# Rework of the small RMS-norm vector operations in the front, and reordering of the output-phase preparation (row sums, held stores, deferred adds, norm sums) in a hybrid attention/pool kernel

A Trainium2 kernel in Tile, reviewed for correctness before it was run.

## The reference

~~~python
import jax, jax.numpy as jnp
from jax import lax
import numpy as np
D_MODEL = 1024
BATCH = 1
SEQ = 2048
DEPTH = 1
DEC_BATCH = 1
DEC_SEQ = 64
PAST_LEN = 4096
CHUNK = 64
QBLK = 128
SB_HEADS = 8
SB_HEAD_DIM = 128
SB_WIDTH = SB_HEADS * SB_HEAD_DIM
POOL_WINDOWS = (2, 4, 8, 16)
POOL_GROUPS = len(POOL_WINDOWS)
POOL_WIDTH = D_MODEL
POOL_GROUP_DIM = POOL_WIDTH // POOL_GROUPS
POOL_BUF = max(POOL_WINDOWS) - 1
IN_COLS = 4 * SB_WIDTH + 2 * POOL_WIDTH + 2 * D_MODEL
EPS = 1e-6
kernel_name = "stickbreak_pool_gated_hybrid_step"
def rmsnorm(x, g):
    xf = x.astype(jnp.float32)
    y = xf * lax.rsqrt(jnp.mean(xf * xf, axis=-1, keepdims=True) + EPS)
    return (y * g.astype(jnp.float32)).astype(x.dtype)
def split_proj(h, w_in):
    z = h @ w_in
    offs = np.cumsum([SB_WIDTH] * 4 + [POOL_WIDTH] * 2).tolist()
    q, k, v, ga, u, gb, mg = jnp.split(z, offs, axis=-1)
    b, t = h.shape[0], h.shape[1]
    hs = (b, t, SB_HEADS, SB_HEAD_DIM)
    return q.reshape(hs), k.reshape(hs), v.reshape(hs), ga, u, gb, mg
def stick_breaking(q, k, v, q_start):
    b, tq = q.shape[0], q.shape[1]
    tk = k.shape[1]
    z = jnp.einsum('bqhd,bkhd->bhqk', q, k,
                   preferred_element_type=jnp.float32) * (SB_HEAD_DIM ** -0.5)
    qpos = q_start + jnp.arange(tq)
    kpos = jnp.arange(tk)
    mask = kpos[None, :] < qpos[:, None]
    log_beta = jax.nn.log_sigmoid(z)
    log_1m = jnp.where(mask, log_beta - z, 0.0)
    after = lax.cumsum(log_1m, axis=3, reverse=True) - log_1m
    a = jnp.where(mask, jnp.exp(log_beta + after), 0.0)
    out = jnp.einsum('bhqk,bkhd->bqhd', a, v.astype(jnp.float32))
    return out.astype(q.dtype).reshape(b, tq, SB_WIDTH)
def multi_scale_pool(u, buf, pos_start, w_pool, pool_scale):
    b, t = u.shape[0], u.shape[1]
    ext = jnp.concatenate([buf.astype(u.dtype), u], axis=1).astype(jnp.float32)
    cs = jnp.cumsum(ext, axis=1)
    cs = jnp.concatenate([jnp.zeros_like(cs[:, :1]), cs], axis=1)
    pos = pos_start + jnp.arange(t)
    uf = u.astype(jnp.float32)
    outs = []
    for g, w in enumerate(POOL_WINDOWS):
        sl = slice(g * POOL_GROUP_DIM, (g + 1) * POOL_GROUP_DIM)
        hi = cs[:, POOL_BUF + 1:POOL_BUF + 1 + t, sl]
        lo = cs[:, POOL_BUF + 1 - w:POOL_BUF + 1 - w + t, sl]
        cnt = jnp.minimum(pos + 1, w).astype(jnp.float32)[None, :, None]
        outs.append((hi - lo) / cnt - uf[..., sl])
    p = jnp.concatenate(outs, axis=-1).astype(u.dtype)
    p = jnp.einsum('btgc,gcd->btgd', p.reshape(b, t, POOL_GROUPS, POOL_GROUP_DIM), w_pool)
    return p.reshape(b, t, POOL_WIDTH) * pool_scale
def merge_out(x, att, ga, pb, gb, mg, w_br_a, w_br_b, w_out):
    y_a = (att * jax.nn.silu(ga)) @ w_br_a
    y_b = (pb * jax.nn.silu(gb)) @ w_br_b
    gate = jax.nn.sigmoid(mg)
    m = gate[..., :D_MODEL] * y_a + gate[..., D_MODEL:] * y_b
    return x + m @ w_out
def setup_inputs(seed: int = 0) -> dict:
    key = jax.random.key(seed)
    ks = jax.random.split(key, 13)
    f = jnp.float32
    nrm = lambda k, s, sc: jax.random.normal(k, s, f) * sc
    return {
        "x_prompt": nrm(ks[0], (BATCH, SEQ, D_MODEL), 1.0),
        "x_sample": nrm(ks[1], (DEC_BATCH, DEC_SEQ, D_MODEL), 1.0),
        "cache_k": nrm(ks[2], (DEPTH, DEC_BATCH, PAST_LEN, SB_HEADS, SB_HEAD_DIM), 1.0),
        "cache_v": nrm(ks[3], (DEPTH, DEC_BATCH, PAST_LEN, SB_HEADS, SB_HEAD_DIM), 1.0),
        "state_pool": nrm(ks[4], (DEPTH, DEC_BATCH, POOL_BUF, POOL_WIDTH), 1.0),
        "norm_g": 1.0 + nrm(ks[5], (DEPTH, D_MODEL), 0.05),
        "w_in": nrm(ks[6], (DEPTH, D_MODEL, IN_COLS), D_MODEL ** -0.5),
        "w_pool": nrm(ks[7], (DEPTH, POOL_GROUPS, POOL_GROUP_DIM, POOL_GROUP_DIM), POOL_GROUP_DIM ** -0.5),
        "pool_scale": 1.0 + nrm(ks[8], (DEPTH, POOL_WIDTH), 0.1),
        "w_br_a": nrm(ks[9], (DEPTH, SB_WIDTH, D_MODEL), SB_WIDTH ** -0.5),
        "w_br_b": nrm(ks[10], (DEPTH, POOL_WIDTH, D_MODEL), POOL_WIDTH ** -0.5),
        "w_out": nrm(ks[11], (DEPTH, D_MODEL, D_MODEL), D_MODEL ** -0.5),
        "final_g": 1.0 + nrm(ks[12], (D_MODEL,), 0.05),
    }
def reference(x_prompt, x_sample, cache_k, cache_v, state_pool, norm_g, w_in, w_pool,
              pool_scale, w_br_a, w_br_b, w_out, final_g):
    xp, xs = x_prompt, x_sample
    past_len = cache_k.shape[2]
    kp_l, vp_l, pp_l, ks_l, vs_l, ps_l = [], [], [], [], [], []
    for l in range(DEPTH):
        h = rmsnorm(xp, norm_g[l])
        q, k, v, ga, u, gb, mg = split_proj(h, w_in[l])
        n_blk = xp.shape[1] // QBLK
        att = jnp.concatenate(
            [stick_breaking(q[:, i * QBLK:(i + 1) * QBLK], k[:, :(i + 1) * QBLK],
                            v[:, :(i + 1) * QBLK], i * QBLK) for i in range(n_blk)], axis=1)
        zero_buf = jnp.zeros((xp.shape[0], POOL_BUF, POOL_WIDTH), u.dtype)
        pb = multi_scale_pool(u, zero_buf, 0, w_pool[l], pool_scale[l])
        xp = merge_out(xp, att, ga, pb, gb, mg, w_br_a[l], w_br_b[l], w_out[l])
        kp_l.append(k)
        vp_l.append(v)
        pp_l.append(u[:, -POOL_BUF:])
        h = rmsnorm(xs, norm_g[l])
        q, k, v, ga, u, gb, mg = split_proj(h, w_in[l])
        k_all = jnp.concatenate([cache_k[l].astype(k.dtype), k], axis=1)
        v_all = jnp.concatenate([cache_v[l].astype(v.dtype), v], axis=1)
        att = stick_breaking(q, k_all, v_all, past_len)
        buf = state_pool[l].astype(u.dtype)
        pb = multi_scale_pool(u, buf, past_len, w_pool[l], pool_scale[l])
        xs = merge_out(xs, att, ga, pb, gb, mg, w_br_a[l], w_br_b[l], w_out[l])
        ks_l.append(k)
        vs_l.append(v)
        ps_l.append(jnp.concatenate([buf, u], axis=1)[:, -POOL_BUF:])
    y_prompt = rmsnorm(xp, final_g)
    y_sample = rmsnorm(xs, final_g)
    return (y_prompt, y_sample, jnp.stack(kp_l), jnp.stack(vp_l), jnp.stack(pp_l),
            jnp.stack(ks_l), jnp.stack(vs_l), jnp.stack(ps_l))
_drawn_inputs = setup_inputs
def setup_inputs(seed=0):
    import zlib
    import numpy as np
    out = dict(_drawn_inputs(seed))
    spreads = {}
    factors = {'cache_k': 5.235}
    for name, (base, spread) in spreads.items():
        noise = np.random.default_rng([zlib.crc32(name.encode()), seed]).standard_normal(out[name].shape)
        drawn = base * np.exp(spread * noise) if base else spread * noise
        out[name] = __import__('jax').numpy.asarray(drawn.astype(out[name].dtype))
    for name, factor in factors.items():
        out[name] = (out[name] * factor).astype(out[name].dtype)
    return out
~~~

## The kernel before

This version passed the check below.

Parts that the change does not touch are left out, as marked.

~~~python
from contextlib import ExitStack
import concourse.bass as bass
import concourse.tile as tile
from concourse import bass_utils, mybir
from concourse.masks import make_identity
from concourse._compat import with_exitstack
F32 = mybir.dt.float32
F32R = mybir.dt.float32r
AF = mybir.ActivationFunctionType
ALU = mybir.AluOpType
PSUM = bass.MemoryType.PSUM
DRAM = bass.MemoryType.DRAM
P = 128
D = 1024
KT = D // P
H = 8
DH = 128
SEQ = 2048
DEC = 64
PAST = 4096
RA = SEQ // 2 + DEC
RB = SEQ // 2
R = SEQ + DEC
WINDOWS = (2, 4, 8, 16)
BUF = 15
EPS = 1e-6
SCALE = DH ** -0.5
NEG = -1e30
OFF_Q, OFF_K, OFF_V, OFF_GA, OFF_U, OFF_GB, OFF_M = (i * 1024 for i in range(7))
GROUPS_A = ((0, 512), (512, 256), (768, 320))
GROUPS_B = ((0, 512), (512, 512))
FINE_A = ((0, 256), (256, 256), (512, 256), (768, 320))
FINE_B = ((0, 256), (256, 256), (512, 256), (768, 256))
NR = 352
WFORMS = ("b11", "b21", "t2", "t1", "t3", "b22", "t4")
# ... lines 36 to 42 left out
):
# ... lines 44 to 50 left out
    dram = ctx.enter_context(tc.tile_pool(name="dram", bufs=1, space=DRAM))
    aT_d = dram.tile([D, R], F32, name="aT_d")
    bT_d = dram.tile([D, R], F32, name="bT_d")
    gb_d = dram.tile([D, R], F32, name="gb_d")
    sm_d = dram.tile([2 * D, R], F32, name="sm_d")
    mp_d = dram.tile([D, R], F32, name="mp_d")
    m_d = dram.tile([D, R], F32, name="m_d")
    tw_d = dram.tile([3, 4, D // 2, D // 2], F32, name="tw_d")
    const = ctx.enter_context(tc.tile_pool(name="const", bufs=1))
    ident = const.tile([P, P], F32, name="ident")
    make_identity(nc, ident)
    identr = const.tile([P, P], F32R, name="identr")
    rstd = const.tile([P, 17], F32, name="rstd")
    def split(hi, lo, src, eng=None):
        if eng == "v":
            nc.vector.tensor_copy(hi, src)
        else:
            nc.scalar.copy(hi, src)
        (nc.gpsimd if eng == "g" else nc.vector).tensor_tensor(lo, src, hi.bitcast(F32), op=ALU.subtract)
    def rsqrt_of_mean(out, ss, tmp):
        v = tmp[0]
        nc.vector.tensor_scalar(v, ss, 1.0 / D, EPS, op0=ALU.mult, op1=ALU.add)
        nc.scalar.activation(tmp[1], v, AF.Sqrt)
        nc.vector.reciprocal(out, tmp[1])
        nc.vector.tensor_tensor(tmp[1], out, out, op=ALU.mult)
        nc.vector.tensor_tensor(tmp[1], tmp[1], v, op=ALU.mult)
        nc.vector.tensor_scalar(tmp[1], tmp[1], -0.5, 1.5, op0=ALU.mult, op1=ALU.add)
        nc.vector.tensor_tensor(out, out, tmp[1], op=ALU.mult)
    def row_tile(half, i):
        if half == 0 and i == 8:
            return xs, DEC
        r0 = half * 1024 + i * P
# ... lines 83 to 93 left out
    def run(*gens):
        gens = [[g, t, 0.0] for g, t in gens if g is not None]
        while gens:
            g = min(gens, key=lambda x: x[2] / x[1])
# ... lines 98 to 116 left out
    with ExitStack() as front:
        pool = front.enter_context(tc.tile_pool(name="front", bufs=1, side="left"))
        psum = front.enter_context(tc.tile_pool(name="fpsum", bufs=2, space=PSUM))
        sidex = ExitStack()
        side = sidex.enter_context(tc.tile_pool(name="side", bufs=1, side="right"))
        attx = ExitStack()
        attp = attx.enter_context(tc.tile_pool(name="attp", bufs=1, side="right"))
        def stage(name):
            return side.tile([P, 528], F32, name=name, tag="st", bufs=4)
        def outgoing(name):
            return pool.tile([P, 512], F32, name=name, tag="out", bufs=3)
        mask2 = side.tile([P, DEC], F32R, name="mask2")
        ident2 = side.tile([P, DEC], F32, name="ident2")
        pscale = side.tile([P, KT], F32, name="pscale")
        icnt = side.tile([P, 16], F32, name="icnt")
        hist = side.tile([P, KT, BUF], F32, name="hist")
        shist = side.tile([P, KT, BUF], F32, name="shist")
        ss = pool.tile([P, 17], F32, name="ss")
        sq = [pool.tile([P, 17], F32, name=f"sq{i}") for i in range(2)]
        nc.vector.memset(ss, 1.0)
        nc.scalar.activation(sq[0], ss, AF.Sqrt)
        hhi = pool.tile([P, KT, RA], F32R, name="hhi")
        hlo = pool.tile([P, KT, RA], F32R, name="hlo")
        def square_sum(c, b, m, xt):
            jk = attp.tile([P, 528], F32, name="jk", tag="be", bufs=8)
            acc = pool.tile([P, 1], F32, name="acc", tag="acc", bufs=4)
            nc.scalar.activation(jk[0:m, 0:512], xt[0:m, 0:512], AF.Square,
                                 accum_out=ss[0:m, c:c + 1] if b == 0 else acc[0:m])
            if b == 1:
                nc.vector.tensor_tensor(ss[0:m, c:c + 1], ss[0:m, c:c + 1], acc[0:m], op=ALU.add)
        def root(c0, n):
            rsqrt_of_mean(rstd[:, c0:c0 + n], ss[:, c0:c0 + n], [t[:, c0:c0 + n] for t in sq])
        def load_x(half, i, b, t):
            src, m = row_tile(half, i)
            nc.sync.dma_start(t[0:m, 0:512], src[:, b * 512:(b + 1) * 512])
            return m
        def norm_gain():
            g = []
            for b in range(2):
                g.append(attp.tile([P, 528], F32, name="g_bc", tag="be", bufs=8))
                nc.sync.dma_start(g[b][:, 0:512], norm_g[0:1, b * 512:(b + 1) * 512].broadcast_to([P, 512]))
            return g
        def normalise(half, i, b, m, xt, gain):
            c = half * 9 + i
            x = xt[0:m, 0:512]
            if b and c > 1:
                nc.vector.tensor_scalar(x, x, rstd[0:m, c:c + 1], None, op0=ALU.mult)
                nc.gpsimd.tensor_tensor(x, x, gain[b][0:m, 0:512], op=ALU.mult)
            else:
                nc.vector.scalar_tensor_tensor(x, x, rstd[0:m, c:c + 1], gain[b][0:m, 0:512],
                                               op0=ALU.mult, op1=ALU.mult)
        def transposed_h(i, b, m, xt):
            tr = psum.tile([P, 512], F32, name="tr")
# ... lines 170 to 177 left out
        def prepare_x0(i0, i1):
            for i in range(i0, i1):
                m = DEC if i == 8 else P
                if 4 <= i < 8:
                    both = attp.tile([P, 2, 512], F32, name="xt2", tag="v", bufs=4)
                for b in range(2):
                    if i < 4:
                        xt = attp.tile([P, 512], F32, name="xt", tag=("khi", "klo")[b], bufs=4)
# ... lines 186 to 191 left out
                    x0[i, b] = xt
            if not gain0:
                gain0.extend(norm_gain())
            root(i0, i1 - i0)
# ... lines 196 to 210 left out
        def build_h1(i0, i1):
            gain = norm_gain()
            for i in range(i0, i1):
                for b in range(2):
                    xt = attp.tile([P, 528], F32, name="xb", tag="be", bufs=8)
# ... lines 216 to 218 left out
        def load_w(src, kts, width, eng=None):
            whi = pool.tile([P, kts, width], F32R, name="whi", tag="whi", bufs=2)
            wlo = pool.tile([P, kts, width], F32R, name="wlo", tag="wlo", bufs=2)
            sv = src.rearrange("(k p) c -> p k c", p=P)
            step = 512 // width
            for k in range(0, kts, step):
                raw = pool.tile([P, step, width], F32, name="raw", tag="raw", bufs=3)
# ... lines 226 to 228 left out
        def proj(groups, slabs, eng=None):
            ws = [load_w(win[:, col:col + P], KT, P, eng) for col, _ in slabs]
            for g, (c0, n) in enumerate(groups):
                for (whi, wlo), (_, evac) in zip(ws, slabs):
                    ps = psum.tile([P, 512], F32, name="pj")
# ... lines 234 to 245 left out
        def gate_evac(half, dst, row, silu):
            def evac(g, c0, n, ps):
                s = outgoing("sgm")
                nc.scalar.activation(s[:, 0:n], ps[:, 0:n], AF.Sigmoid)
                if silu:
                    nc.vector.tensor_tensor(s[:, 0:n], ps[:, 0:n], s[:, 0:n], op=ALU.mult)
                r0 = half * RA + c0
                nc.sync.dma_start(dst[row:row + P, r0:r0 + n], s[:, 0:n])
# ... lines 254 to 258 left out
        def pool_group(half, gi):
# ... lines 260 to 262 left out
            wraw = pool.tile([P, 2, 256], F32, name="wraw", tag="raw", bufs=3)
            nc.sync.dma_start(wraw, w_pool[0, gi].rearrange("(k p) c -> p k c", p=P))
            wphi = side.tile([P, 2, 256], F32R, name="wphi")
            wplo = side.tile([P, 2, 256], F32R, name="wplo")
            split(wphi, wplo, wraw)
            def pooled(hi, lo, t0, n, ext, start):
                cur, width = ext, 1
                while width < w:
                    nxt = side.tile([P, 528], F32, name=f"s{2 * width}")
                    c0 = BUF - w + 2 * width
                    nc.vector.tensor_tensor(nxt[:, c0:BUF + n], cur[:, c0:BUF + n],
                                            cur[:, c0 - width:BUF + n - width], op=ALU.add)
                    cur, width = nxt, width * 2
                b0 = w if start else 0
                if start:
                    nc.vector.tensor_tensor(cur[:, BUF:BUF + w], cur[:, BUF:BUF + w], icnt[:, 0:w], op=ALU.mult)
                    nc.vector.tensor_tensor(cur[:, BUF:BUF + w], cur[:, BUF:BUF + w], ext[:, BUF:BUF + w],
                                            op=ALU.subtract)
                res = cur[:, BUF + b0:BUF + n]
                nc.vector.scalar_tensor_tensor(res, res, 1.0 / w, ext[:, BUF + b0:BUF + n],
                                               op0=ALU.mult, op1=ALU.subtract)
                split(hi[:, t0:t0 + n], lo[:, t0:t0 + n], cur[:, BUF:BUF + n])
            def evac_u(s):
                c = gi * 2 + s
                def evac(g, c0, n, ps):
                    hi = side.tile([P, 512], F32R, name="phi", tag="qhi", bufs=3)
                    lo = side.tile([P, 512], F32R, name="plo", tag="qlo", bufs=3)
                    parts[s, g] = (hi, lo)
                    ext = stage("ext")
                    last = g == len(groups) - 1
                    npr = min(n, 1024 - c0)
                    if g == 0 and half == 0:
                        nc.gpsimd.memset(ext[:, 0:BUF], 0.0)
                    else:
                        nc.vector.tensor_copy(ext[:, 0:BUF], hist[:, c, :])
                    nc.scalar.copy(ext[:, BUF:BUF + npr], ps[:, 0:npr])
                    nc.vector.tensor_copy(hist[:, c, :], ext[:, npr:npr + BUF])
                    if half == 1 and last:
                        defer(2500, lambda: tail_out(c, hist[:, c, :], pool_prompt))
                    if npr < n:
# ... lines 303 to 307 left out
                        pooled(hi, lo, npr, DEC, es, False)
                    pooled(hi, lo, 0, npr, ext, half == 0 and g == 0)
                    if s == 1:
                        for t in range(2):
                            row, r0 = (gi * 2 + t) * P, half * RA + c0
                            gates[t, g] = attp.tile([P, 528], F32, name="gbl", tag="be", bufs=8)
# ... lines 314 to 317 left out
            def mapped(g, c0, n, s):
                r0 = half * RA + c0
                c = gi * 2 + s
                pb = psum.tile([P, 512], F32, name="z")
# ... lines 322 to 328 left out
                nc.vector.scalar_tensor_tensor(bt[:, 0:n], pb[:, 0:n], pscale[:, c:c + 1], bt[:, 0:n],
                                               op0=ALU.mult, op1=ALU.mult)
                nc.sync.dma_start(bT_d[c * P:(c + 1) * P, r0:r0 + n], bt[:, 0:n])
                return 6 * mm_ns(n)
            yield from proj(groups, [(OFF_U + (gi * 2 + s) * P, evac_u(s)) for s in range(2)])
        def tail_out(c, src, dst):
            tr = psum.tile([P, 512], F32, name="tr")
            nc.tensor.transpose(tr[0:BUF, 0:P], src, ident)
            t = side.tile([P, P], F32, name="tl", tag="sgs", bufs=2)
# ... lines 338 to 340 left out
        def constants():
            nc.vector.tensor_copy(identr, ident)
            mtmp = side.tile([P, P], F32, name="mtmp", tag="sgs", bufs=2)
# ... lines 344 to 351 left out
        def load_state():
# ... lines 353 to 357 left out
            def turned():
                tr = psum.tile([P, 512], F32, name="tr")
# ... lines 360 to 367 left out
        sq_d = [dram.tile([P, DEC], F32, name=f"sq_d{i}") for i in range(H)]
        sg_d = [dram.tile([P, DEC], F32, name=f"sg_d{i}") for i in range(H)]
        sk_d = [dram.tile([P, DEC], F32, name=f"sk_d{i}") for i in range(H)]
        sv_d = [dram.tile([DEC, P], F32, name=f"sv_d{i}") for i in range(H)]
        def kchunk():
            return (attp.tile([P, 512], F32R, name="khi", tag="khi", bufs=4),
                    attp.tile([P, 512], F32R, name="klo", tag="klo", bufs=4))
        def vchunk():
            t = attp.tile([P, 2, 512], F32R, name="v", tag="v", bufs=4)
            return t[:, 0], t[:, 1]
        def natural(src, rows, dst):
            tr = psum.tile([P, 512], F32, name="tr")
# ... lines 380 to 389 left out
        def head_proj(half, hd, fine=False):
# ... lines 391 to 398 left out
            def spill(kind, c, o, src):
                if half == 0:
                    if o == 0:
                        kvd[kind, hd, c] = dram.tile([P, 512], F32, name=f"{kind}d{hd}_{c}")
                    n = src.shape[-1]
                    nc.sync.dma_start(kvd[kind, hd, c][:, o:o + n], src)
            def evac_k(g, c0, n, ps):
# ... lines 406 to 434 left out
            def evac_q(g, c0, n, ps):
                npr = min(n, 1024 - c0)
                blk, b0 = c0h + c0 // 512, c0 % 512
                if b0 == 0:
                    out["q"][blk] = (side.tile([P, 512], F32R, name="qhi", tag="qhi", bufs=3),
                                     side.tile([P, 512], F32R, name="qlo", tag="qlo", bufs=3))
                qhi, qlo = out["q"][blk]
                split(qhi[:, b0:b0 + npr], qlo[:, b0:b0 + npr], ps[:, 0:npr])
                if npr < n:
                    t = side.tile([P, P], F32, name="qsm", tag="sgs", bufs=2)
                    nc.scalar.copy(t[:, 0:DEC], ps[:, npr:n])
                    nc.sync.dma_start(sq_d[hd], t[:, 0:DEC])
            def evac_g(g, c0, n, ps):
                npr = min(n, 1024 - c0)
                blk, b0 = c0h + c0 // 512, c0 % 512
                if b0 == 0:
                    turn[0] += 1
                    out["g"][blk] = side.tile([P, 528], F32, name="sga", tag=f"s{2 << turn[0] % 4}")
# ... lines 453 to 455 left out
                if npr < n:
                    t = side.tile([P, P], F32, name="gsm", tag="sgs", bufs=2)
# ... lines 458 to 471 left out
        def weights_of_block(z, off, carry, diag=False, be=None):
            if be is None:
                be = attp.tile([P, 528], F32, name="be", tag="be", bufs=8)
            om = attp.tile([P, 513], F32, name="om", tag="om", bufs=3)
# ... lines 476 to 486 left out
            nxt = attp.tile([P, 1], F32, name="carry", tag="carry", bufs=10)
# ... lines 488 to 490 left out
        def split_weights():
            t = attp.tile([P, 2, 512], F32R, name="a", tag="a", bufs=2)
            return t[:, 0], t[:, 1]
        class Stream:
# ... lines 495 to 506 left out
            def scores(self, n):
# ... lines 508 to 510 left out
                for cc in range(2 * self.half - 1, -1, -1):
                    if cc in out["k"]:
                        continue
                    for kind, chunk in (("k", kchunk), ("v", vchunk)):
                        raw = attp.tile([P, 512], F32, name=f"{kind}back", tag=f"{kind}raw", bufs=2)
# ... lines 516 to 522 left out
                z = psum.tile([P, 512], F32, name="z")
# ... lines 524 to 530 left out
            def transposes(self, n):
                hd, qb, c, j = self.units[n]
                i0 = j if c == qb else 0
                tr = psum.tile([P, 512], F32, name="tr")
# ... lines 535 to 541 left out
            def products(self, n):
# ... lines 543 to 546 left out
                if first:
                    self.acc = psum.tile([P, 512], F32, name="att")
# ... lines 549 to 571 left out
        def sample_stream():
            units = [(hp, c) for hp in range(H // 2) for c in range(PAST // 512, -1, -1)]
            NEW = PAST // 512
            st = {}
            qs, gs, accs, carry = {}, {}, {}, {}
            def keys(n):
# ... lines 578 to 580 left out
                if c == NEW:
                    t = attp.tile([P, 2, 2, DEC], F32, name="sin", bufs=1)
# ... lines 583 to 585 left out
                    gs[hp] = attp.tile([P, 2, DEC], F32, name="sgin", bufs=2)
                    for hh in range(2):
                        nc.sync.dma_start(gs[hp][:, hh, :], sg_d[2 * hp + hh])
                    q2 = [attp.tile([P, 2, P], F32R, name=nm, bufs=1) for nm in ("q2", "q2h")]
# ... lines 590 to 601 left out
                for e in range(2):
                    raw = attp.tile([P, 2, 2 * P], F32, name="kraw", bufs=2)
# ... lines 604 to 606 left out
                for hh in range(2):
                    tr = psum.tile([P, 512], F32, name="tr")
# ... lines 609 to 614 left out
            def scores(n):
# ... lines 616 to 622 left out
                be = attp.tile([P, 528], F32, name="be", tag="be", bufs=8)
                for hh in range(2):
                    khi, klo = ks[hh]
                    z = psum.tile([P, 512], F32, name="z")
# ... lines 627 to 632 left out
                    nc.vector.tensor_tensor(be[own, off:512], z[own, off:512], be[own, off:512], op=ALU.add)
                be, carry[0] = weights_of_block(be, off, None if new else carry[0], be=be)
                vs = []
                for e in range(1 if new else 2):
                    raw = attp.tile([P, 2, 2 * P], F32, name="vraw", bufs=2)
                    v = attp.tile([P, 2, 2, 2, P], F32R, name="v2", tag="v", bufs=4)
# ... lines 639 to 650 left out
            def transposes(n):
# ... lines 652 to 655 left out
                tr = psum.tile([P, 512], F32, name="tr")
                for j in range(nt):
                    nc.tensor.transpose(tr[0:m, j * P:(j + 1) * P], be[:, off + j * m:off + (j + 1) * m], ident)
                a = attp.tile([P, 4, 2, 2, DEC], F32R, name="a2", tag="a", bufs=2)
# ... lines 660 to 663 left out
            def products(n):
                hp, c = units[n]
                a, vs, m, nt = st.pop(n)
                if c == NEW:
                    accs[0] = psum.tile([P, 512], F32, name="att")
                acc = accs[0]
                for j in range(nt):
                    for hh in range(2):
                        nc.tensor.matmul(acc[:, hh * 256:(hh + 1) * 256],
                                         a[0:m, j, hh].rearrange("p s q -> p (s q)"),
                                         vs[j // 2][0:m, j % 2, hh].rearrange("p s d -> p (s d)"),
                                         start=c == NEW and hh == 0, stop=c == 0 and j == nt - 1 and hh == 1)
                if c == 0:
                    parts = []
                    for hh in range(2):
                        o = side.tile([P, P], F32, name="as", tag="sgs", bufs=2)
                        nc.scalar.copy(o, acc[:, hh * 256:hh * 256 + P])
                        nc.vector.tensor_tensor(o, acc[:, hh * 256 + P:(hh + 1) * 256], o, op=ALU.add)
                        parts.append(o)
                    def done():
                        tr = psum.tile([P, 512], F32, name="tr")
# ... lines 685 to 687 left out
                        nc.vector.tensor_tensor(o2[:, 0:P], tr[:, 0:P], gs[hp].rearrange("p h q -> p (h q)"),
                                                op=ALU.mult)
                        for hh in range(2):
                            k = 2 * hp + hh
# ... lines 692 to 705 left out
        SAMPLE_NS = 32 * 3070.0 + 4 * 1500.0
        def heads_phase(half, first):
# ... lines 708 to 710 left out
            for hd in range(H - 1):
                run((att.steps(hd), att.head_ns(hd)), (head_proj(half, hd + 1), pns),
                    (stats1(), 8.0) if half == 0 and hd == 2 else (None, 0))
                if half == 0 and hd == 2:
                    load_state()
            settle(True)
            return chain(att.steps(H - 1), att.steps(None)), att.head_ns(H - 1) + 6000.0
        fine_ns = 2 * 24 * mm_ns(256)
        first = head_proj(0, 0, True)
# ... lines 720 to 756 left out
        wright = ctx.enter_context(tc.tile_pool(name="wright", bufs=1, side="right"))
        rform = ctx.enter_context(tc.tile_pool(name="rform", bufs=1, side="right"))
        wpool = {nm: wright for nm in WFORMS[:4]}
        weights = (w_br_a[0], w_br_b[0], w_out[0])
        def kept_tile(name):
            return rform.tile([P, 2, NR], F32, name=name, tag="kept", bufs=4)
# ... lines 763 to 765 left out
        def weight_sums(i):
            for k in range(4):
# ... lines 768 to 771 left out
                for j, out, x, y in differences(t):
                    nc.gpsimd.tensor_tensor(out, x, y, op=ALU.subtract)
                    nc.gpsimd.dma_start(tw_d[i, j, k * P:(k + 1) * P, :], out)
                yield 1.0
        def sums_step(i, k):
            t = {}
            for h in range(2):
                r = h * 512 + k * P
                raw = wright.tile([P, 2, 512], F32, name="wraw", bufs=2)
# ... lines 781 to 783 left out
            def compute():
                for j, out, x, y in differences(t):
                    nc.vector.tensor_tensor(out, x, y, op=ALU.subtract)
                    nc.gpsimd.dma_start(tw_d[i, j, k * P:(k + 1) * P, :], out)
            return compute
# ... lines 789 to 791 left out
        def form_half(i, nm, k, pin=False):
# ... lines 793 to 797 left out
            raw = wright.tile([P, 2, 512], F32, name="wraw", bufs=2)
            pinned(nc.sync.dma_start(raw, src[k * P:(k + 2) * P].rearrange("(k p) c -> p k c", p=P)), pin)
            def halves():
                if k == 0:
                    wf[i, nm] = [wpool[nm].tile([P, 4, 512], F32R, name=f"{nm}{part}") for part in ("hi", "lo")]
                hi, lo = (t[:, k:k + 2] for t in wf[i, nm])
                pinned(nc.scalar.copy(hi, raw), pin)
                pinned(nc.vector.tensor_tensor(lo, raw, hi.bitcast(F32), op=ALU.subtract), pin)
            return halves
        def forms(i, nms, pin=False):
# ... lines 808 to 815 left out
        def row_form():
            return [rform.tile([P, 4, NR], F32R, name=nm, bufs=2) for nm in ("rhi", "rlo")]
        wf, rf = {}, {}
        def before_closing():
            yield from weight_sums(0)
            yield from weight_sums(1)
            for p in range(2):
                hi, lo = rf[p] = row_form()
                for k in (0, 2):
                    raw = wright.tile([P, 2, 512], F32, name="wraw", bufs=2)
# ... lines 826 to 833 left out
    wleft = ctx.enter_context(tc.tile_pool(name="wleft", bufs=1, side="left"))
    wpool.update((nm, wleft) for nm in WFORMS[4:])
    def product(ps, stat, mov, first, cols, rows):
        for k in range(4):
            nc.tensor.matmul(ps, stat[0][:, k, cols], mov[0][:, k, rows], start=first and k == 0, stop=False,
                             skip_group_check=True)
            nc.tensor.matmul(ps, stat[0][:, k, cols], mov[1][:, k, rows], start=False, stop=False,
# ... lines 841 to 843 left out
    E = mybir.EngineType
    bpsum = ctx.enter_context(tc.tile_pool(name="bpsum", bufs=2, space=PSUM))
    ahead = {}
    def kept(ps, name):
        t = kept_tile(name)
        if len(ps.shape) == 2:
            t = t.rearrange("p a b -> p (a b)")[0:ps.shape[0], 0:ps.shape[1]]
        nc.scalar.copy(t, ps)
        return t
    pairs = [(half * RA + i * P, half * 1024 + i * P) for half in range(2) for i in range(0, 8, 2)]
    merged, of, s34 = {}, {}, {}
    def fetch(n):
        r0 = pairs[n][0]
        merged[n] = [pool.tile([P, 4, 256], F32, name=nm) for nm in ("mt", "mb")]
        for h in range(2):
            nc.sync.dma_start(merged[n][h], m_d[h * 512:(h + 1) * 512, r0:r0 + 256].rearrange("(k p) r -> p k r", p=P))
    def residual(src, m):
        xt = pool.tile([P, D], F32, name="xo", bufs=4)
# ... lines 862 to 866 left out
    def blocks(n):
        top, bot = merged[n]
        return top[:, :, 0:P], bot[:, :, 0:P], top[:, :, P:], bot[:, :, P:]
    def group(n, names, srcs):
        hi, lo = (t.rearrange("p a b -> p (a b)")[:, 0:len(names) * 512].rearrange("p (j k c) -> p j k c", k=4, c=P)
                  for t in row_form())
# ... lines 873 to 875 left out
    def out_a(n):
        r11, r12, r21, r22 = blocks(n)
        group(n, ("a11", "a12"), (r11, r12))
    def sum_tile(name):
        t = gates.tile([P, 2, NR], F32, name=name, tag="mp", bufs=3)
        return t.rearrange("p a b -> p (a b)")[:, 0:512].rearrange("p (k c) -> p k c", k=4)
    def out_b(n):
        r11, r12, r21, r22 = blocks(n)
        s1, s2 = sum_tile("s1"), sum_tile("s2")
        s34[n] = [kept_tile(nm).rearrange("p a b -> p (a b)")[:, 0:512].rearrange("p (k c) -> p k c", k=4)
                  for nm in ("s3", "s4")]
        nc.vector.tensor_tensor(s1, r21, r22, op=ALU.add)
        nc.vector.tensor_tensor(s2, s1, r11, op=ALU.subtract)
        group(n, ("s2", "s1"), (s2, s1))
        nc.vector.tensor_tensor(s34[n][0], r11, r21, op=ALU.subtract)
        nc.vector.tensor_tensor(s34[n][1], r12, s2, op=ALU.subtract)
    def out_c(n):
        group(n, ("s3", "s4"), s34.pop(n))
    def out_d(n):
        t = wright.tile([P, 2, 512], F32R, name="a22", tag="wraw", bufs=2)
        of[n, "a22"] = [t[:, j].rearrange("p (k c) -> p k c", k=4) for j in range(2)]
        split(*of[n, "a22"], blocks(n)[3])
    with tc.manual_schedule(engines={E.PE, E.DVE, E.Activation, E.SP}):
        gates = ctx.enter_context(tc.tile_pool(name="gates", bufs=1, side="left"))
        rowx = ExitStack()
        rowp = rowx.enter_context(tc.tile_pool(name="rowp", bufs=1, side="left"))
# ... lines 902 to 905 left out
        def load_rows(s, nm):
# ... lines 907 to 909 left out
            raws[nm] = rowp.tile([P, 4, NR], F32, name=nm)
            r0 = (2 * t + a) * NR
            nc.sync.dma_start(raws[nm], src[b * 512:(b + 1) * 512, r0:r0 + NR].rearrange("(k p) r -> p k r", p=P))
        def sum3():
            raws["s3"] = rowp.tile([P, 4, NR], F32, name="s3")
            nc.vector.tensor_tensor(raws["s3"], raws["r11"], raws["r21"], op=ALU.subtract)
        def sum12():
            nc.vector.tensor_tensor(raws["r21"], raws["r21"], raws["r22"], op=ALU.add)
            nc.vector.tensor_tensor(raws["r11"], raws["r21"], raws["r11"], op=ALU.subtract)
        def sum4():
            nc.vector.tensor_tensor(raws["r12"], raws["r12"], raws["r11"], op=ALU.subtract)
        def make(s):
            if s < len(order):
                rf[s] = row_form()
                split(rf[s][0], rf[s][1], raws[("r11", "r12", "r11", "r21", "s3", "r12", "r22")[order[s][2]]])
        def where(n):
            i, t, a, c = leave[n]
            return i, c, slice((2 * t + a) * NR, (2 * t + a + 1) * NR)
        def load_gate(n):
            if n < len(leave):
                i, c, rs = where(n)
                sgs_[n] = gates.tile([P, 2, NR], F32, name="sg", bufs=5)
                r0 = i * D + c * P
                nc.sync.dma_start(sgs_[n], sm_d[r0:r0 + 2 * P, rs].rearrange("(j p) r -> p j r", p=P))
        def load_other(n):
            if n < len(leave) and leave[n][0]:
                i, c, rs = where(n)
                mps[n] = gates.tile([P, 2, NR], F32, name="mp", bufs=3)
                nc.sync.dma_start(mps[n], mp_d[c * P:(c + 2) * P, rs].rearrange("(j p) r -> p j r", p=P))
        count = [0]
        def emit(src, other, hold=False):
# ... lines 941 to 943 left out
            sg = sgs_.pop(n)
            if other is not None:
                nc.vector.tensor_tensor(other, src, other, op=ALU.add)
                src = other
            nc.vector.tensor_tensor(sg, src, sg, op=ALU.mult)
            def leaves():
                if i:
                    nc.vector.tensor_tensor(sg, sg, mps.pop(n), op=ALU.add)
                nc.gpsimd.dma_start((mp_d, m_d)[i][c * P:(c + 2) * P, rs].rearrange("(j p) r -> p j r", p=P), sg)
                load_other(n + 2)
# ... lines 954 to 958 left out
        for i, base, nms, at in ((0, 2, WFORMS[4:], [5, 6, 7, 8, 9, 10]),
# ... lines 960 to 962 left out
            for h in at:
                when.setdefault(h, []).append(None)
        sums_at = {11 + 4 * k: k for k in range(4)}
        def weights_at(h):
            if h - 2 in sums_at:
                pending.pop()()
            for w in when.get(h, ()):
                if w is not None:
                    wnext[0] = forms(*w)
                next(wnext[0])
            if h in sums_at:
                pending.append(sums_step(2, sums_at[h]))
        pending = []
        wnext = [None]
        for nm in ("r21", "r11", "r22"):
            load_rows(0, nm)
        for n in range(3):
# ... lines 980 to 983 left out
        for s, (i, t, p) in enumerate(order):
            r = rf.pop(s)
            more = s - p + 7 < len(order)
            for cc in range(2):
                if p == 0:
                    xs_[cc] = bpsum.tile([P, 2, 512], F32, name="x")
                elif p in (1, 3):
                    ys_[cc] = bpsum.tile([P, 2, 512], F32, name="y")
                acc = (xs_ if p in (0, 2, 4, 6) else ys_)[cc]
                for j in range(2):
                    c = 2 * cc + j
                    product(acc[:, j, 0:NR], wf[i, WFORMS[p]], r, p in (0, 1, 3),
                            slice(c * P, (c + 1) * P), slice(0, NR))
                out = acc[:, :, 0:NR]
                if p == 0:
                    x1[cc] = kept(out, "x1")
# ... lines 1000 to 1009 left out
                elif s + 1 < len(order):
                    emit(out, None)
                elif cc == 0:
                    held = emit(out, None, True)
                    out_a(0)
                else:
                    tail = emit(out, None, True)
                    held()
                    out_b(0)
                    tail()
                if cc == 1:
                    make(s + 2)
                    if p == 0:
                        sum4()
                    if more and p == 5:
                        sum3()
                    if more and p == 6:
                        sum12()
                if not more and (p, cc) == (4, 1):
                    rowx.close()
                    pool = ctx.enter_context(tc.tile_pool(name="back", bufs=1, side="left"))
                    fetch(0)
                weights_at(2 * s + cc)
                if more and (p, cc) in ((2, 0), (3, 0), (5, 0), (5, 1)):
                    load_rows(s + 7 - p, {2: "r11", 3: "r21", 5: ("r12", "r22")[cc]}[p])
                if not more and (p, cc) == (5, 1):
                    xts = residuals(0)
        left, right, whole, cols = slice(0, 512), slice(512, 1024), slice(0, 512), slice(0, P)
        g_bc = []
        done = []
        def norm_sums(i):
            xt, m, _ = done[i]
            for b in range(2):
                jk = pool.tile([P, 512], F32, name="bjk")
                nc.scalar.activation(jk[0:m], xt[0:m, b * 512:(b + 1) * 512], AF.Square,
                                     accum_out=acc[b][0:m, i:i + 1])
        def norm_root(n=2, m=P):
            nc.vector.tensor_tensor(acc[0][0:m, 0:n], acc[0][0:m, 0:n], acc[1][0:m, 0:n], op=ALU.add)
            nc.vector.tensor_scalar(acc[2][0:m, 0:n], acc[0][0:m, 0:n], 1.0 / D, EPS, op0=ALU.mult, op1=ALU.add)
            nc.scalar.activation(acc[3][0:m, 0:n], acc[2][0:m, 0:n], AF.Sqrt)
        def norm_scale(n=2, m=P):
            v, tmp, out = (acc[j][0:m, 0:n] for j in (2, 3, 4))
            nc.vector.reciprocal(out, tmp)
            nc.vector.tensor_tensor(tmp, out, out, op=ALU.mult)
            nc.vector.tensor_tensor(tmp, tmp, v, op=ALU.mult)
            nc.vector.tensor_scalar(tmp, tmp, -0.5, 1.5, op0=ALU.mult, op1=ALU.add)
            nc.vector.tensor_tensor(out, out, tmp, op=ALU.mult)
            for i in range(n):
                xt, m, dst = done[i]
                for b in range(2):
                    bs = slice(b * 512, (b + 1) * 512)
                    nc.vector.scalar_tensor_tensor(xt[0:m, bs], xt[0:m, bs], acc[4][0:m, i:i + 1], g_bc[b][0:m],
                                                   op0=ALU.mult, op1=ALU.mult)
                    nc.gpsimd.dma_start(dst[:, bs], xt[0:m, bs])
        def join(xt, bs, ps, other):
            if other is None:
                nc.vector.tensor_tensor(xt[:, bs], ps, xt[:, bs], op=ALU.add)
                return
            nc.vector.tensor_tensor(other, ps, other, op=ALU.add)
            if n:
                nc.vector.tensor_tensor(xt[:, bs], xt[:, bs], other, op=ALU.add)
            else:
                late.append((xt, bs, other))
        def add_late():
            while late:
                xt, bs, other = late.pop(0)
                nc.vector.tensor_tensor(xt[:, bs], xt[:, bs], other, op=ALU.add)
        late = []
        def accumulator(nm):
            return bpsum.tile([P, 2, 512], F32, name=nm)[:, 0]
        for n, (_, r) in enumerate(pairs):
            wo = {nm: wf.get((2, nm)) for nm in WFORMS}
            f = {nm: of.pop((n, nm)) for nm in ("a11", "a12", "s2", "s1")}
            last = n + 1 == len(pairs)
            x = accumulator("x")
            product(x, f["a11"], wo["b11"], True, cols, whole)
            x1 = kept(x, "x1")
            if n:
                norm_sums(1)
            else:
                weights_at(85)
# ... lines 1091 to 1098 left out
            f.update((nm, of.pop((n, nm))) for nm in ("s3", "s4"))
            if not last:
                fetch(n + 1)
            else:
                tail = [pool.tile([P, 4, 256], F32, name=nm) for nm in ("mt", "mb")]
                for h in range(2):
                    src = m_d[h * 512:(h + 1) * 512, 1024:RA].rearrange("(k p) r -> p k r", p=P)
                    nc.sync.dma_start(tail[h][:, :, 0:DEC], src)
            product(x, f["s2"], wo["t2"], False, cols, whole)
            x2 = kept(x, "x2")
            if n:
# ... lines 1110 to 1112 left out
            y = accumulator("y")
            product(y, f["s1"], wo["t1"], True, cols, whole)
            x5 = kept(y, "x5")
            if n == 0:
                weights_at(88)
                out_d(0)
                wo["t4"] = wf[2, "t4"]
                acc = [pool.tile([P, 2], F32, name=f"acc{i}") for i in range(5)]
                for b in range(2):
                    t = gates.tile([P, 2, NR], F32, name="fg_bc", tag="sg", bufs=5)
                    g_bc.append(t.rearrange("p a b -> p (a b)")[:, 0:512])
                    nc.sync.dma_start(g_bc[b], final_g.rearrange("(a d) -> a d", a=1)[:, b * 512:(b + 1) * 512].broadcast_to([P, 512]))
            if n and not last:
                out_a(n + 1)
            if last:
                both = row_form()
                for h in range(2):
# ... lines 1130 to 1132 left out
            join(xts[1], right, x, x5)
            nxt = residuals(n + 1) if not last else [residual(xs, DEC)]
            product(y, f["s4"], wf[2, "b22"], False, cols, whole)
            join(xts[0], right, y, x2)
            if n == 0:
                out_a(1)
            add_late()
            done = [(xts[i], P, yp[r + i * P:r + (i + 1) * P]) for i in range(2)]
            if not last:
                out_b(n + 1)
            product(x, of.pop((n, "a22")), wo["t4"], False, cols, whole)
            norm_sums(0)
            join(xts[1], left, x, None)
            if not last:
                out_d(n + 1)
            xts = nxt
        xt = xts[0]
        norm_sums(1)
        norm_root()
        for b, terms in enumerate((((0, "b11"), (1, "b21")), ((0, "b11"), (0, "t1"), (1, "b22")))):
# ... lines 1153 to 1165 left out
            t = kept(ps[DEC:P], "low")
            nc.vector.tensor_tensor(xt[0:DEC, bs], t, xt[0:DEC, bs], op=ALU.add)
            nc.vector.tensor_tensor(xt[0:DEC, bs], ps[0:DEC], xt[0:DEC, bs], op=ALU.add)
        norm_sums(0)
        norm_root(1, DEC)
        norm_scale(1, DEC)
_INS = ['x_prompt', 'x_sample', 'cache_k', 'cache_v', 'state_pool', 'norm_g', 'w_in', 'w_pool',
        'pool_scale', 'w_br_a', 'w_br_b', 'w_out', 'final_g']
_OUTS = [((1, SEQ, D), 'float32'), ((1, DEC, D), 'float32'),
         ((1, 1, SEQ, H, DH), 'float32'), ((1, 1, SEQ, H, DH), 'float32'), ((1, 1, BUF, D), 'float32'),
         ((1, 1, DEC, H, DH), 'float32'), ((1, 1, DEC, H, DH), 'float32'), ((1, 1, BUF, D), 'float32')]
def kernel(**inputs):
# ... lines 1178 to 1184 left out
    for name in _INS:
        a = _np.ascontiguousarray(inputs[name])
        arrays[f"in_{name}_dram"] = a
        args.append(nc.dram_tensor(f"in_{name}_dram", a.shape, _mybir.dt.from_np(a.dtype), kind="ExternalInput").ap())
    for i, (shape, dtype) in enumerate(_OUTS):
        dt = _mybir.dt.from_np(_np.dtype(dtype))
        args.append(nc.dram_tensor(f"out_{i}_dram", shape, dt, kind="ExternalOutput").ap())
# ... lines 1192 to 1197 left out
~~~

## The change

The author rewrites the short rsqrt and square-sum chains as fused `scalar_tensor_tensor` instructions, with a small constant tile that holds epsilon, so that the chain has fewer VectorE steps. The half-0 normalisation stays wholly on VectorE instead of sharing work with GpSimd. At the seam into the output projection, `out_b` now starts its first sum before the held store and places the deferred residual adds after the operand split. The first pair's `norm_sums(0)` and the second pair's `out_d` move into the next trip, so the matrix engine's next operands are ready sooner.

~~~diff
--- before.py
+++ after.py
@@ -60,23 +60,25 @@
     ident = const.tile([P, P], F32, name="ident")
     make_identity(nc, ident)
     identr = const.tile([P, P], F32R, name="identr")
     rstd = const.tile([P, 17], F32, name="rstd")
+    eps = const.tile([P, 8], F32, name="eps")
+    nc.vector.memset(eps, EPS)
     def split(hi, lo, src, eng=None):
         if eng == "v":
             nc.vector.tensor_copy(hi, src)
         else:
             nc.scalar.copy(hi, src)
         (nc.gpsimd if eng == "g" else nc.vector).tensor_tensor(lo, src, hi.bitcast(F32), op=ALU.subtract)
     def rsqrt_of_mean(out, ss, tmp):
         v = tmp[0]
-        nc.vector.tensor_scalar(v, ss, 1.0 / D, EPS, op0=ALU.mult, op1=ALU.add)
+        stt = nc.vector.scalar_tensor_tensor
+        stt(v, ss, 1.0 / D, eps[:, 0:ss.shape[1]], op0=ALU.mult, op1=ALU.add)
         nc.scalar.activation(tmp[1], v, AF.Sqrt)
         nc.vector.reciprocal(out, tmp[1])
-        nc.vector.tensor_tensor(tmp[1], out, out, op=ALU.mult)
-        nc.vector.tensor_tensor(tmp[1], tmp[1], v, op=ALU.mult)
-        nc.vector.tensor_scalar(tmp[1], tmp[1], -0.5, 1.5, op0=ALU.mult, op1=ALU.add)
-        nc.vector.tensor_tensor(out, out, tmp[1], op=ALU.mult)
+        stt(tmp[1], out, -0.5, out, op0=ALU.mult, op1=ALU.mult)
+        stt(tmp[1], tmp[1], 1.0, v, op0=ALU.mult, op1=ALU.mult)
+        stt(out, tmp[1], 1.5, out, op0=ALU.add, op1=ALU.mult)
     def row_tile(half, i):
         if half == 0 and i == 8:
             return xs, DEC
         r0 = half * 1024 + i * P
@@ -142,9 +144,10 @@
             acc = pool.tile([P, 1], F32, name="acc", tag="acc", bufs=4)
             nc.scalar.activation(jk[0:m, 0:512], xt[0:m, 0:512], AF.Square,
                                  accum_out=ss[0:m, c:c + 1] if b == 0 else acc[0:m])
             if b == 1:
-                nc.vector.tensor_tensor(ss[0:m, c:c + 1], ss[0:m, c:c + 1], acc[0:m], op=ALU.add)
+                nc.vector.scalar_tensor_tensor(ss[0:m, c:c + 1], ss[0:m, c:c + 1], 1.0, acc[0:m],
+                                               op0=ALU.mult, op1=ALU.add)
         def root(c0, n):
             rsqrt_of_mean(rstd[:, c0:c0 + n], ss[:, c0:c0 + n], [t[:, c0:c0 + n] for t in sq])
         def load_x(half, i, b, t):
             src, m = row_tile(half, i)
@@ -158,9 +161,9 @@
             return g
         def normalise(half, i, b, m, xt, gain):
             c = half * 9 + i
             x = xt[0:m, 0:512]
-            if b and c > 1:
+            if b and c > 8:
                 nc.vector.tensor_scalar(x, x, rstd[0:m, c:c + 1], None, op0=ALU.mult)
                 nc.gpsimd.tensor_tensor(x, x, gain[b][0:m, 0:512], op=ALU.mult)
             else:
                 nc.vector.scalar_tensor_tensor(x, x, rstd[0:m, c:c + 1], gain[b][0:m, 0:512],
@@ -878,16 +881,21 @@
         group(n, ("a11", "a12"), (r11, r12))
     def sum_tile(name):
         t = gates.tile([P, 2, NR], F32, name=name, tag="mp", bufs=3)
         return t.rearrange("p a b -> p (a b)")[:, 0:512].rearrange("p (k c) -> p k c", k=4)
-    def out_b(n):
+    def out_b(n, held=None, then=None):
         r11, r12, r21, r22 = blocks(n)
-        s1, s2 = sum_tile("s1"), sum_tile("s2")
+        s1 = sum_tile("s1")
+        nc.vector.tensor_tensor(s1, r21, r22, op=ALU.add)
+        if held:
+            held()
+        s2 = sum_tile("s2")
+        nc.vector.tensor_tensor(s2, s1, r11, op=ALU.subtract)
+        group(n, ("s2", "s1"), (s2, s1))
+        if then:
+            then()
         s34[n] = [kept_tile(nm).rearrange("p a b -> p (a b)")[:, 0:512].rearrange("p (k c) -> p k c", k=4)
                   for nm in ("s3", "s4")]
-        nc.vector.tensor_tensor(s1, r21, r22, op=ALU.add)
-        nc.vector.tensor_tensor(s2, s1, r11, op=ALU.subtract)
-        group(n, ("s2", "s1"), (s2, s1))
         nc.vector.tensor_tensor(s34[n][0], r11, r21, op=ALU.subtract)
         nc.vector.tensor_tensor(s34[n][1], r12, s2, op=ALU.subtract)
     def out_c(n):
         group(n, ("s3", "s4"), s34.pop(n))
@@ -1013,10 +1021,9 @@
                     held = emit(out, None, True)
                     out_a(0)
                 else:
                     tail = emit(out, None, True)
-                    held()
-                    out_b(0)
+                    out_b(0, held)
                     tail()
                 if cc == 1:
                     make(s + 2)
                     if p == 0:
@@ -1083,8 +1090,11 @@
             last = n + 1 == len(pairs)
             x = accumulator("x")
             product(x, f["a11"], wo["b11"], True, cols, whole)
             x1 = kept(x, "x1")
+            if n == 1:
+                norm_sums(0)
+                out_d(1)
             if n:
                 norm_sums(1)
             else:
                 weights_at(85)
@@ -1135,16 +1145,16 @@
             product(y, f["s4"], wf[2, "b22"], False, cols, whole)
             join(xts[0], right, y, x2)
             if n == 0:
                 out_a(1)
-            add_late()
             done = [(xts[i], P, yp[r + i * P:r + (i + 1) * P]) for i in range(2)]
             if not last:
-                out_b(n + 1)
+                out_b(n + 1, then=add_late)
             product(x, of.pop((n, "a22")), wo["t4"], False, cols, whole)
-            norm_sums(0)
+            if n:
+                norm_sums(0)
             join(xts[1], left, x, None)
-            if not last:
+            if n and not last:
                 out_d(n + 1)
             xts = nxt
         xt = xts[0]
         norm_sums(1)
~~~

## The check

The check is the build for the chip, then a run in the instruction-level simulator with its race detector on. The run must end, and the outputs must be finite and agree with the reference within bounds. The ways it can end:

A. it passes
B. a data race: two accesses to the same memory (SBUF, PSUM or DRAM) that nothing orders, a PSUM bank conflict among them
C. a semaphore race: a wait that different increments can meet, or an increment or clear that is not ordered with a wait and can change what the wait sees
D. deadlock or hang: instructions wait on each other for ever, whether the build finds the cycle, the simulator stops, or the run times out
E. NaN or inf turns up in an output or on the way
F. wrong values: finite, but they differ from the reference by more than the check allows
G. a read of memory that was never written or still holds another tile's data, or an access out of bounds
H. the build refuses the kernel: no space, an operand or instruction that the hardware rules do not allow, or a check of the builder such as low-precision accumulation
I. the chip stops the program with an error

## The review, before the run

**Rsqrt chain.** With `tmp[0]` as v, the new code forms `ss * (1/D) + eps`, takes the Sqrt and the reciprocal, then forms `-0.5*out*out`, multiplies by v, and computes `(tmp + 1.5) * out`. This is the same Newton step as before, up to the order of rounding. The argument order (out, in0, scalar, in1) matches existing calls such as `scalar_tensor_tensor(res, res, 1.0 / w, ext...)`. The in-place uses cover identical elements, and all operands start at partition 0. The whole of `eps` is written by `memset`, and `ss` is preset to 1.0, so nothing unwritten is read.

**Width of eps.** The slice `eps[:, 0:ss.shape[1]]` needs n <= 8. Half 1 has eight row tiles. Half 0 has nine, but `prepare_x0(i0, i1)` roots `i1 - i0` columns, and `if not gain0` shows that it is called in parts. A single nine-column call would break this, but the code does not suggest one.

**normalise.** `c > 8` sends every half-0 tile through the existing fused branch. The product `(x * rstd) * gain` is the same.

**SBUF.** `eps` adds 32 bytes per partition. Summing the visible front tiles with 32-byte padding gives about 1,152 for const, 98,720 for front, 35,872 for side and 76,704 for attp. That is about 212,448 of about 212,800 bytes (the Trainium skill's SBUF page gives about 208 KiB usable). The fit is tight, but a few hundred bytes remain before any hidden tiles.

**The `mp` tag, three slots, at the seam.** `leaves` of trip n calls `load_other(n + 2)`. Before `held()`, the live tiles are therefore the gate partners of the last two emits, N-2 and N-1. `s1` takes the third slot, whose old tile N-3 was read earlier on VectorE. `held()` then reads N-2, and only after that does `s2` get its first write, into that freed slot. `tail()` still reads N-1 from its own slot. Creating `s2` before `held()` would not matter, but writing it there would have blocked VectorE; the code writes it after.

**s1 before held.** `s1` waits for `fetch(0)`, which was issued at (p, cc) == (4, 1). It reads rows 0..255 of `m_d`, stored in the t = 0 blocks. The held stores cover the last rows and come later in the trace, so no cycle forms.

**The `kept` tag, four slots.** On trip 0 the deferred `join` calls keep x1, x5 and x2 alive. The order of first writes is s3(0), s4(0), x1, x2, x5, s3(1), s4(1), x1(1). s4(1) needs x1's slot, and `then()` runs `add_late` before s3 and s4 are written. x1(1) then takes one of the others, which are also free. `late` is filled only when n is 0, and that trip is not the last, so dropping the plain `add_late()` loses no add.

**norm_sums.** Trip 0 skips `norm_sums(0)`. Trip 1 performs it while `done` still names trip 0's tiles, after `add_late` and before `norm_sums(1)`. From trip 1 on it runs at the end of the trip, as before. Each tile's first column is summed exactly once. `acc` exists from trip 0.

**out_d.** out_d(0) is unchanged, out_d(1) moves to the head of trip 1, and out_d(2) onward run at the end of trips 1 to 6. Each `of.pop((n, "a22"))` therefore finds its entry. `merged` has one slot per name. out_d(1) reads merged[1] before `fetch(2)` is issued, so the in-order SP queue waits only on earlier work. The `wraw` tag has two slots; a22(2) takes a22(0)'s slot, last read at the end of trip 0.

**PSUM.** The x and y tags take two banks times two buffers each, 8 banks in all. No accumulator changes its writers or readers.

**Row forms.** The order of `row_form` first writes is unchanged; neither `held` nor `add_late` allocates one.

Least trusted is the mp/kept slot order around `out_b`, because these engines run in written order. It closes by count. The SBUF margin and the eps width come next.

Chances: A 0.90, B 0.01, C 0.005, D 0.03, E 0.005, F 0.015, G 0.01, H 0.02, I 0.005.

Forecast: A.

## The result

The version passed the check.

## An earlier try

An earlier version of this change deadlocked:

~~~text
DeadlockException: Deadlock detected!
Tile s4_27327 (needed by I-27338, InstTensorTensor from kernel.py::897) is waiting for a slot of tag 'kept' of pool 'rform' (bufs=4); all of that tag's slots are held by s3_27326, x1_27206, x2_27254, x5_27273.
Tile mb_27406 (needed by I-27408, InstDMACopy from kernel.py::862) is waiting for a slot of tag 'mb' (without tag= or offset=, a tile's tag is its name) of pool 'back' (bufs=1); all of that tag's slots are held by mb_27239.
If the tiles on a line above must be live at the same time, raise bufs= for their tag or give some of them another tag.
  line 1201, in kernel: with _tile.TileContext(nc) as tc:
~~~

From that version to this one:

~~~diff
--- before.py
+++ after.py
@@ -876,29 +876,31 @@
         for j, (nm, src) in enumerate(zip(names, srcs)):
             split(hi[:, j], lo[:, j], src)
             of[n, nm] = (hi[:, j], lo[:, j])
     def out_a(n):
         r11, r12, r21, r22 = blocks(n)
         group(n, ("a11", "a12"), (r11, r12))
     def sum_tile(name):
         t = gates.tile([P, 2, NR], F32, name=name, tag="mp", bufs=3)
         return t.rearrange("p a b -> p (a b)")[:, 0:512].rearrange("p (k c) -> p k c", k=4)
-    def out_b(n, held=None):
+    def out_b(n, held=None, then=None):
         r11, r12, r21, r22 = blocks(n)
         s1 = sum_tile("s1")
-        s34[n] = [kept_tile(nm).rearrange("p a b -> p (a b)")[:, 0:512].rearrange("p (k c) -> p k c", k=4)
-                  for nm in ("s3", "s4")]
         nc.vector.tensor_tensor(s1, r21, r22, op=ALU.add)
         if held:
             held()
         s2 = sum_tile("s2")
         nc.vector.tensor_tensor(s2, s1, r11, op=ALU.subtract)
         group(n, ("s2", "s1"), (s2, s1))
+        if then:
+            then()
+        s34[n] = [kept_tile(nm).rearrange("p a b -> p (a b)")[:, 0:512].rearrange("p (k c) -> p k c", k=4)
+                  for nm in ("s3", "s4")]
         nc.vector.tensor_tensor(s34[n][0], r11, r21, op=ALU.subtract)
         nc.vector.tensor_tensor(s34[n][1], r12, s2, op=ALU.subtract)
     def out_c(n):
         group(n, ("s3", "s4"), s34.pop(n))
     def out_d(n):
         t = wright.tile([P, 2, 512], F32R, name="a22", tag="wraw", bufs=2)
         of[n, "a22"] = [t[:, j].rearrange("p (k c) -> p k c", k=4) for j in range(2)]
         split(*of[n, "a22"], blocks(n)[3])
     with tc.manual_schedule(engines={E.PE, E.DVE, E.Activation, E.SP}):
@@ -1140,20 +1142,19 @@
             product(x, f["s3"], wo["t3"], False, cols, whole)
             join(xts[1], right, x, x5)
             nxt = residuals(n + 1) if not last else [residual(xs, DEC)]
             product(y, f["s4"], wf[2, "b22"], False, cols, whole)
             join(xts[0], right, y, x2)
             if n == 0:
                 out_a(1)
             done = [(xts[i], P, yp[r + i * P:r + (i + 1) * P]) for i in range(2)]
             if not last:
-                out_b(n + 1)
-            add_late()
+                out_b(n + 1, then=add_late)
             product(x, of.pop((n, "a22")), wo["t4"], False, cols, whole)
             if n:
                 norm_sums(0)
             join(xts[1], left, x, None)
             if n and not last:
                 out_d(n + 1)
             xts = nxt
         xt = xts[0]
         norm_sums(1)
~~~

## Which parts matter

Each of these was run through the same check:

- the change without its part at lines 72 to 78 (from `nc.vector.tensor_scalar(v, ss, 1.0 / D, EPS, op0=ALU.mult, op1=ALU.add`) of the kernel before: passed the check
- the change without its part at lines 146 to 162 (from `nc.vector.tensor_tensor(ss[0:m, c:c + 1], ss[0:m, c:c + 1], acc[0:m], `) of the kernel before: passed the check

## Why

**The deferred adds and the `kept` tag (four slots).** An earlier try decides this one. Its only shown differences from the passing version are where `add_late()` runs and where the `s3`/`s4` tiles are created in `out_b`.

In trip 0, `join` with a kept tile does not finish with it. It appends to `late`, because `n` is 0, and `add_late` is the last reader.

- From `out_b(0)` up to that point, the first writes in the tag are s3(0), s4(0), x1, x2, x5.
- `out_c(0)` is the last reader of s3(0) and s4(0), which by count leaves room for x5 and s3(1).
- s4(1) then finds s3(1), x1, x2 and x5 in the four slots.

In the earlier try, `out_b(n + 1)` came first in code order, with the write of s4 in it, and `add_late()` came after. Both run on VectorE, whose order is the written order under `manual_schedule`. The write of s4 waited for a slot that only `add_late` could free, and `add_late` stood behind it.

The message lists those four holders. They were written in trip 0, because in later trips `join` reads the kept tile at once and `late` stays empty.

The message's second line is a consequence. `s4` is `r12 - s2`, and `r12` is a block of `mb`. `fetch(1)` made that tile between x1 and x2, and the tile numbers follow that order. The fetch in the next trip waits for a slot that the stuck subtraction still holds.

The passing version calls `then()` after `group(n, ("s2", "s1"), (s2, s1))` and before the writes of s3 and s4, so three slots are free in time. A tile takes its slot at its first write, so the moved `s34[n]` lines alone should not matter. That half was not run separately.

**The held store and the `mp` tag (three slots).** At the seam, the tiles that the last two emits still need hold two slots, and `s1` takes the third. `held()` reads one of the two through `mps.pop(n)`, and only then is `s2` written. Writing `s2` ahead of `held()` would repeat the same pattern on VectorE (not run).

**Norm sums.** Trip 0 skips `norm_sums(0)` through `if n:`. Trip 1 does it under `if n == 1:` while `done` still names trip 0's row tiles. The deferred adds precede it in code and write the same `xt`, so that dependence orders the two. Without the head call, column 0 of `acc` would be read unwritten for the first pair (not run).

**`out_d(1)`.** It moves to the head of trip 1, ahead of that trip's fetch and of the `of.pop((n, "a22"))` that needs it. The end-of-trip call is guarded by `n and not last`, so each pair is prepared exactly once.

**The rsqrt chain.** `-0.5*out*out`, times v, then `(tmp + 1.5) * out` is the old Newton step regrouped. The run with the old chain kept also passed, so neither form matters to the result. `eps` has eight columns, so no call may be wider. The calls that fix the widths are left out above, and the passing build and run are the evidence.

**Square sum and normalise.** The run without the part at lines 146 to 162 passed as well. With `c > 8`, half 0 takes the fused branch with the same product.

**Not settled.** No run isolates the seam reorder, the moved `norm_sums(0)` or the moved `out_d(1)`. They are shown to pass only together. How much SBUF room is left is not shown.

## On a chip

The Trainium skill's "ScalarE: Activation LUTs" page says that the `Sqrt` step is a table fit with a loose budget, measured up to 58 ULP on [1,2). The Newton step in the code should shrink that error, but no chip run is shown. Whether the reordering saves time is not shown by anything above.

## The review in hindsight

The forecast was right, and the place named as least trusted, "the mp/kept slot order around `out_b`", is where the earlier try deadlocked. The deciding step was the count of `kept` first writes, "s3(0), s4(0), x1, x2, x5, s3(1), s4(1), x1(1)", followed by "`then()` runs `add_late` before s3 and s4 are written". Those are the same four slots and the same holders as in the tool's message for the other order. Reading s4(1) as needing x1's slot is a fair simplification: any of x1, x2 or x5 would do, and one `add_late` call frees all three.

Two steps leave something open. The SBUF total of about 212,448 bytes covers only visible tiles, as the review itself says, so the remaining few hundred bytes are no proof of fit; the passing build supplies that. For the `wraw` tag the review places a22(2) but not a22(1), the tile whose preparation was moved. Its slot is the other one of two, and who held it last was left unstated. Neither gap changed the result.

## What to carry to other kernels

When reads are deferred so that other work can start sooner, list the first writes of the tag in code order and mark where each holder has its last read. If every slot is held and each holder's last read stands behind the waiting write on an engine that runs in written order, the build reports a deadlock. Here moving one deferred-add call from after a preparation step to the middle of it, along with the lines that create `s3` and `s4`, separated a deadlock from a pass. In a multi-line deadlock message, find the line that explains the others: the second wait here followed from the first.
